# A change to a kernel

A Trainium2 kernel in raw Bass for eight cores. Each change is traced through the code before it is run; then its result is given, and at the end why.

## The inputs

From the reference program:

~~~python
D_MODEL = 2048
BATCH = 4
SEQ = 2048
DEPTH = 1
N_META = 16
S5_WIDTH = 1024
S5_GROUP = 16
S5_GROUPS = S5_WIDTH // S5_GROUP
S5_STATE = 64
N_DIR = 2
CONV_WIDTH = 1024
CONV_K = 3
FFN_HIDDEN = ((math.ceil(8 * D_MODEL / 3) + 255) // 256) * 256
IN_COLS = S5_WIDTH + 3 * CONV_WIDTH + 2 * D_MODEL
RMS_EPS = 1e-6
DT_MIN = 1e-3
DT_MAX = 1e-1
LAM_RE_MAX = -1e-4
kernel_name = 'hybrid_s5_shortconv_gated_encoder_block'
def setup_inputs(seed: int = 0) -> dict:
    key = jax.random.key(seed)
    ks = jax.random.split(key, 32)
    f32 = jnp.float32
    G, P, Q = S5_GROUPS, S5_STATE, S5_GROUP
    def nrm(k, shape, scale):
        return jax.random.normal(k, shape, f32) * scale
    x = nrm(ks[0], (BATCH, SEQ, D_MODEL), 1.0)
    meta = nrm(ks[1], (N_META, D_MODEL), 1.0)
    g_mix_pre = 1.0 + nrm(ks[2], (DEPTH, D_MODEL), 0.02)
    g_mix_post = 1.0 + nrm(ks[3], (DEPTH, D_MODEL), 0.02)
    g_ffn_pre = 1.0 + nrm(ks[4], (DEPTH, D_MODEL), 0.02)
    g_ffn_post = 1.0 + nrm(ks[5], (DEPTH, D_MODEL), 0.02)
    w_in = nrm(ks[6], (DEPTH, D_MODEL, IN_COLS), D_MODEL ** -0.5)
    gate_b = nrm(ks[7], (DEPTH, 2 * D_MODEL), 0.01)
    n_idx = jnp.arange(P, dtype=f32)
    lam_re = -0.5 + nrm(ks[8], (DEPTH, N_DIR, G, P), 0.01)
    lam_im = math.pi * n_idx + nrm(ks[9], (DEPTH, N_DIR, G, P), 0.01)
    log_dt = jax.random.uniform(ks[10], (DEPTH, N_DIR, G), f32,
                                math.log(DT_MIN), math.log(DT_MAX))
    b_re = nrm(ks[11], (DEPTH, N_DIR, G, P, Q), (2.0 * Q) ** -0.5)
    b_im = nrm(ks[12], (DEPTH, N_DIR, G, P, Q), (2.0 * Q) ** -0.5)
    c_re = nrm(ks[13], (DEPTH, N_DIR, G, Q, P), (2.0 * P) ** -0.5)
    c_im = nrm(ks[14], (DEPTH, N_DIR, G, Q, P), (2.0 * P) ** -0.5)
    d_skip = nrm(ks[15], (DEPTH, S5_WIDTH), 1.0)
    w_glu = nrm(ks[16], (DEPTH, S5_WIDTH, S5_WIDTH), S5_WIDTH ** -0.5)
    b_glu = nrm(ks[17], (DEPTH, S5_WIDTH), 0.01)
    w_s_up = nrm(ks[18], (DEPTH, S5_WIDTH, D_MODEL), S5_WIDTH ** -0.5)
    conv_w = nrm(ks[19], (DEPTH, CONV_K, CONV_WIDTH), CONV_K ** -0.5)
    conv_b = nrm(ks[20], (DEPTH, CONV_WIDTH), 0.01)
    w_c_up = nrm(ks[21], (DEPTH, CONV_WIDTH, D_MODEL), CONV_WIDTH ** -0.5)
    w_o = nrm(ks[22], (DEPTH, D_MODEL, D_MODEL), D_MODEL ** -0.5)
    w_ffn_in = nrm(ks[23], (DEPTH, D_MODEL, 2 * FFN_HIDDEN), D_MODEL ** -0.5)
    w_ffn_out = nrm(ks[24], (DEPTH, FFN_HIDDEN, D_MODEL), FFN_HIDDEN ** -0.5)
    return {'x': x, 'meta': meta, 'g_mix_pre': g_mix_pre, 'g_mix_post': g_mix_post,
            'g_ffn_pre': g_ffn_pre, 'g_ffn_post': g_ffn_post, 'w_in': w_in, 'gate_b': gate_b,
            'lam_re': lam_re, 'lam_im': lam_im, 'log_dt': log_dt, 'b_re': b_re, 'b_im': b_im,
            'c_re': c_re, 'c_im': c_im, 'd_skip': d_skip, 'w_glu': w_glu, 'b_glu': b_glu,
            'w_s_up': w_s_up, 'conv_w': conv_w, 'conv_b': conv_b, 'w_c_up': w_c_up,
            'w_o': w_o, 'w_ffn_in': w_ffn_in, 'w_ffn_out': w_ffn_out}
~~~

## The kernel

This version passes the check below. Parts that the changes do not touch are left out, as marked.

~~~python
import math
from contextlib import ExitStack
import numpy as np
import ml_dtypes
import concourse.bass as bass
import concourse.mybir as mybir
from concourse.ap import AP
from concourse.bass_utils import run_bass_kernel_spmd
F32 = mybir.dt.float32
BF16 = mybir.dt.bfloat16
I32 = mybir.dt.int32
ALU = mybir.AluOpType
AF = mybir.ActivationFunctionType
D = 2048
NTOK = 1024
NROW = 2080
NCH = 260
FFN = 5632
NFC = FFN // 128
TWO_PI = 2.0 * math.pi
SIN_S = 1.0 - 1e-5
MAGIC = 1.5 * 2.0 ** 23
NCORES = 8
LO = 16512
HI = 229376
NPOS = (130, 258)
HELD = (0, 2, 4)
LATE = (6, 8, 12, 14)
EARLY = (1, 3, 5, 7, 9, 10, 11, 13, 15)
TABLE_SET = {AF.Sqrt: "sqrt", AF.Exp: "exp", AF.Gelu_apprx_tanh: "gelu", AF.Sin: "silu", AF.Tanh: "silu", AF.Silu: "silu"}
def mk(v, dims, off=0):
    return AP(v.tensor, v.offset + off, [list(v.ap[0])] + [list(d) for d in dims])
class Op:
    def __init__(self, idx, eng, fns, cost, deps, prio, dma, slot, table, lag):
        self.idx, self.eng, self.fns, self.cost, self.deps = idx, eng, fns, cost, deps
        self.prio, self.dma, self.slot, self.table, self.lag = prio, dma, slot, table, lag
        self.is_output = False
class Sched:
    ENG = ("pe", "act", "dve", "pool", "sp")
    DMA_RATE = 330e3
    PIECE = 8
    BASE = {"A": 0, "S": 100000, "M": 300000}
    BASE_D = {"pe": 200000, "act": 50000, "dve": 50000, "pool": 50000, "sp": 50000}
    def __init__(self, nc, stack):
        self.nc, self.stack = nc, stack
        self.eng = {"pe": nc.tensor, "act": nc.scalar, "dve": nc.vector, "pool": nc.gpsimd, "sp": nc.sync}
        self.ops = []
        self.last_w, self.readers, self.seen = {}, {}, set()
        self.inherit, self.touch, self.tiles = {}, {}, []
        self.stream = "A"
        self.sub = None
    def tile(self, name, shape, dtype, addr):
        nbytes = int(np.prod(shape[1:])) * (2 if dtype == BF16 else 4)
        lo, hi = addr, addr + nbytes
        assert LO + hi <= HI, ("SBUF overflow", name, hi)
        assert name not in self.touch, name
        self.inherit[name] = [n for (n, a, b) in self.tiles if a < hi and lo < b]
        self.touch[name] = set()
        self.tiles.append((name, lo, hi))
        return self.nc.alloc_sbuf_tensor_at(name, list(shape), dtype, offset=LO + addr)
    def add(self, eng, fns, cost, reads, writes, dma=None, slot=None, table=None, lag=0.0, early=0):
        idx = len(self.ops)
        deps = set()
        for k in list(reads) + list(writes):
            tn = k[0] if isinstance(k, tuple) else k
            if k not in self.seen:
                self.seen.add(k)
                for n in self.inherit.get(tn, ()):
                    deps |= self.touch[n]
            if tn in self.touch:
                self.touch[tn].add(idx)
        for k in reads:
            if k in self.last_w:
                deps.add(self.last_w[k])
            if isinstance(k, tuple) and k[0] == "ps":
                for r in self.readers.get(k, ()):
                    if self.ops[r].eng != eng:
                        deps.add(r)
        for k in writes:
            rd = self.readers.get(k, ())
            deps.update(rd)
            if k in self.last_w and not rd:
                deps.add(self.last_w[k])
        for k in reads:
            self.readers.setdefault(k, []).append(idx)
        for k in writes:
            self.last_w[k] = idx
            self.readers[k] = []
        base = self.BASE_D[eng] if self.stream == "D" else self.BASE[self.stream]
        if eng == "pe" and self.stream == "S":
            base = -50000
        prio = ((base + self.sub if self.sub is not None else base) - early, idx)
        self.ops.append(Op(idx, eng, fns, cost, deps, prio, dma, slot, table, lag))
        return self.ops[-1]
    def order(self):
# ... lines 96 to 98 left out
        for o in self.ops:
            left[o.idx] = len(o.deps)
            for d in o.deps:
                users[d].append(o.idx)
        ready = {e: [] for e in self.ENG}
        at = [0.0] * n
        end = [0.0] * n
        for o in self.ops:
            if left[o.idx] == 0:
                ready[o.eng].append(o.idx)
        free = {e: 0.0 for e in self.ENG}
        dma_free = 0.0
        table = None
        out = []
        self.start_at = at
        while len(out) < n:
            best = None
            for e in self.ENG:
                if not ready[e]:
                    continue
                t = max(free[e], min(at[i] for i in ready[e]))
                i = min((i for i in ready[e] if at[i] <= t + 0.09), key=lambda i: self.ops[i].prio)
                t = max(t, at[i])
                if best is None or t < best[0]:
                    best = (t, i, e)
            t, i, e = best
            o = self.ops[i]
            ready[e].remove(i)
            cost = o.cost
            if o.table is not None and o.table != table:
                cost += 1.3
                table = o.table
            free[e] = t + cost
            if o.dma is not None:
                s = max(t + cost, dma_free)
                dma_free = s + o.dma / self.DMA_RATE
# ... lines 135 to 137 left out
            at[i] = t
            out.append(i)
            for u in users[i]:
                left[u] -= 1
                lat = 0.25 if self.ops[u].eng != e else 0.0 if e == "pe" else 0.08
                at[u] = max(at[u], end[i] + lat + self.ops[u].lag)
                if left[u] == 0:
                    ready[self.ops[u].eng].append(u)
        self.model_end = max(end)
        return out
    def emit(self):
        seq = self.order()
        sem = {e: self.stack.enter_context(self.nc.semaphore("s_" + e)) for e in self.ENG}
# ... lines 151 to 154 left out
        def wait(e, src, val):
            if src == e and e == "pe":
                return
            if src not in cnt:
                val = dcnt[src]
            if known[e].get(src, 0) >= val:
                return
            known[e][src] = val
            self.eng[e].wait_ge(sem[src] if src in cnt else dsem[src], val)
        for i in seq:
# ... lines 165 to 172 left out
            if o.dma is not None:
                if o.slot not in dsem:
                    dsem[o.slot] = self.stack.enter_context(self.nc.semaphore("d_" + o.slot))
# ... lines 176 to 188 left out
        self.n_sems = len(dsem) + len(cnt)
    def dma(self, q, out, in_, nbytes, slot, reads=(), writes=(), is_output=False, lag=0.0):
        o = self.add(q, [lambda e: e.dma_start(out=out, in_=in_)], 1.0 if q == "pool" else 0.4, reads, writes, dma=nbytes, slot=slot, lag=lag)
        o.is_output = is_output
    def mms(self, items, reads, writes, lag=0.0):
        def one(o, l, r, st, sp):
            return lambda e: e.matmul(o, lhsT=l, rhs=r, start=st, stop=sp)
        n = self.PIECE if self.stream == "D" else len(items)
        for i in range(0, len(items), n):
            part = items[i:i + n]
            self.add("pe", [one(*it[:5]) for it in part], sum(max(0.025, it[5] / 2400.0 + 0.0025) for it in part), reads, writes, lag=lag)
    def transposes(self, items, reads, writes, early=100000):
        def one(o, i, idn):
            return lambda e: e.transpose(out=o, in_=i, identity=idn)
        self.add("pe", [one(*it) for it in items], 0.08 * len(items), reads, writes, early=early)
    def act(self, out, in_, func, n, reads, writes, bias=0.0, scale=1.0, accum=None):
        ap = (not isinstance(bias, float)) + (not isinstance(scale, float))
        cost = 0.19 + 0.09 * ap + n / 1200.0 + (0.19 if accum is not None else 0.0)
        kw = {} if accum is None else {"accum_out": accum}
        if func == AF.Copy and isinstance(scale, float) and scale == 1.0:
            fn = lambda e: e.copy(out=out, in_=in_)
        elif isinstance(bias, float) and bias == 0.0:
            fn = lambda e: e.activation(out=out, in_=in_, func=func, scale=scale, **kw)
        else:
            fn = lambda e: e.activation(out=out, in_=in_, func=func, bias=bias, scale=scale, **kw)
        self.add("act", [fn], cost, reads, writes, table=TABLE_SET.get(func))
    def tt(self, out, a, b, op, n, reads, writes, f=1.0):
        self.add("dve", [lambda e: e.tensor_tensor(out=out, in0=a, in1=b, op=op)], (n * f + 151) / 960.0, reads, writes)
    def stt(self, out, in0, scalar, in1, op0, op1, n, reads, writes):
        self.add("dve", [lambda e: e.scalar_tensor_tensor(out=out, in0=in0, scalar=scalar, in1=in1, op0=op0, op1=op1)],
                 (n + 151) / 960.0, reads, writes)
    def ts(self, out, in0, s1, s2, op0, op1, n, reads, writes, f=0.5):
        if s2 is None:
            fn = lambda e: e.tensor_scalar(out=out, in0=in0, scalar1=s1, scalar2=None, op0=op0)
        else:
            fn = lambda e: e.tensor_scalar(out=out, in0=in0, scalar1=s1, scalar2=s2, op0=op0, op1=op1)
        self.add("dve", [fn], (n * f + 151) / 960.0, reads, writes)
    def scan(self, out, d0, d1, n, reads, writes):
        self.add("dve", [lambda e: e.tensor_tensor_scan(out=out, data0=d0, data1=d1, initial=0.0, op0=ALU.mult, op1=ALU.add)],
                 (2 * n + 151) / 960.0, reads, writes)
    def copy(self, out, in_, n, reads, writes, f=1.0):
        self.add("dve", [lambda e: e.tensor_copy(out=out, in_=in_)], (n * f + 151) / 960.0, reads, writes)
    def memset(self, out, val, reads, writes):
        self.add("dve", [lambda e: e.memset(out, val)], 0.07, reads, writes)
    def fill(self, out, val, reads, writes):
        self.add("pool", [lambda e: e.memset(out, val)], 0.15, reads, writes)
    def recip(self, out, in_, reads, writes):
        self.add("dve", [lambda e: e.reciprocal(out=out, in_=in_)], 0.17, reads, writes)
    def rsum(self, out, in_, reads, writes):
        self.add("dve", [lambda e: e.tensor_reduce(out=out, in_=in_, axis=mybir.AxisListType.X, op=ALU.add)], 0.17, reads, writes)
def build_nc():
    nc = bass.Bass("TRN2", target_bir_lowering=False)
    with ExitStack() as stack:
        S = Sched(nc, stack)
        _program(nc, S)
        S.emit()
    print("model", round(S.model_end, 1), "us,", S.n_sems, "semaphores")
    return nc
def _program(nc, S):
    def din(name, shape, dt=F32):
        return nc.dram_tensor(name, list(shape), dt, kind="ExternalInput").ap()
    def scratch(name, shape, dt):
        return nc.dram_tensor(name, list(shape), dt, kind="Internal").ap()
    xseq = din("xseq", [NROW, D])
# ... lines 253 to 258 left out
    gains_d = din("gains", [4, 128, D])
# ... lines 260 to 266 left out
    out_d = nc.dram_tensor("out", [NTOK, D], F32, kind="ExternalOutput").ap()
# ... lines 268 to 270 left out
    gs_d = scratch("gs_d", [16, 128, NTOK], F32)
    hs_d = scratch("hs_d", [NTOK, D], F32)
    ps = [nc.alloc_psum_tensor("ps%d" % i, [128, 512], F32) for i in range(8)]
    pools = {"s": [0, 1, 2, 3], "a": [4, 5], "t": [6, 7], "d": [4, 5, 6, 7], "all": list(range(8))}
    rr = {"s": 0, "a": 0, "t": 0, "d": 0, "all": 0}
    def bank(p):
        i = pools[p][rr[p] % len(pools[p])]
        rr[p] += 1
        return ps[i], ("ps", i)
    def flat(ap):
        n = len(ap.ap) - 1
        names = "abcdef"[:n]
        return ap.rearrange("p " + " ".join(names) + " -> p (" + " ".join(names) + ")")
    cb = S.tile("cb", [128, 464], BF16, 0)
    kpos = S.tile("kpos", [128, 260], F32, 928)
    vecs = S.tile("vecs", [128, 136], F32, 1984)
    hb = S.tile("hb", [128, 40], F32, 2528)
    small = S.tile("small", [128, 64], F32, 2688)
# ... lines 289 to 292 left out
    V_GB, V_BGLU, V_CW, V_CB, V_DSK = 0, 32, 40, 64, 72
    hT = S.tile("hT", [128, 16, 1026], BF16, 3072)
    XIN = [S.tile("xin%d" % i, [128, D], F32, a) for i, a in enumerate((35904, 44096, 52288, 197248))]
    xslot = lambda i: i if i < 4 else (i - 4) % 3
    gpre = S.tile("gpre", [128, D], F32, 60480)
    XS = [S.tile("xs%d" % i, [128, D], BF16, 68672 + 4096 * i) for i in range(2)]
    slot_of = lambda i: (0, 1, 4, 5)[i % 4] if i < 9 else i % 2 if i < 14 else i % 4
    wus = S.tile("wus", [128, 8, 16, 128], BF16, 76864)
    XSE = [S.tile("xs%d" % (4 + i), [128, D], BF16, 109632 + 4096 * i) for i in range(2)]
    XS = dict(enumerate(XS + [None, None] + XSE))
    hTf = S.tile("hTf", [128, 16, 512], BF16, 109632)
    ubuf = S.tile("ubuf", [128, 8, 8, 130], BF16, 126016)
    uedge = S.tile("uedge", [128, 8, 32], BF16, 142656)
    hTe = S.tile("hTe", [128, 16, 32], BF16, 143168)
    tiles = [("own", t) for t in range(6)] + [("edge", 0)] + [("own", t) for t in range(6, 8)] + [("far", t) for t in range(8)]
    def load_x(i):
        kind, t = tiles[i]
        xb, key = XIN[xslot(i)], ("xin%d" % xslot(i),)
        slot = "xin%d" % xslot(i)
        if kind == "edge":
            S.dma("sp", xb[0:16, :], xseq[0:16, :], 131072, slot, writes=[key + (0,)])
            S.dma("sp", xb[16:32, :], xseq[NROW - 16:NROW, :], 131072, slot, writes=[key + (1,)])
        else:
            r0 = 16 + 128 * t + (1024 if kind == "far" else 0)
            for h in range(2 if i == 3 else 1):
                c = slice(1024 * h, 1024 * h + 1024) if i == 3 else slice(0, D)
                S.dma("sp", xb[:, c], xseq[r0:r0 + 128, c], 524288 if i == 3 else 1048576, slot + "h" * h, writes=[key + (h,)] if i == 3 else [key + (0,), key + (1,)])
    g96 = S.tile("g96", [128, 128], F32, 208320)
    gpt = S.tile("gpt", [128, 128], BF16, 208832)
    expo = S.tile("expo", [128, 18 * 64], F32, 159808)
    lam = S.tile("lam_s", [128, 192], F32, 207552)
# ... lines 324 to 330 left out
    GP = [("gpt", q) for q in range(3)]
# ... lines 332 to 343 left out
    GPRE = [("gpre", w) for w in range(4)]
# ... lines 345 to 349 left out
    def norm(i):
        kind, t = tiles[i]
        P = 32 if kind == "edge" else 128
        xb, xk = XIN[xslot(i)], [("xin%d" % xslot(i), 0), ("xin%d" % xslot(i), 1)]
# ... lines 354 to 362 left out
        S.act(sc, sc, AF.Sqrt, 1, [ck], [ck], bias=1e-6, scale=1.0 / D)
# ... lines 364 to 396 left out
    def uproj(src, keys, j0, nj, far):
        off = 0 if far else 2
        for m in range(8):
            pb, pk = bank("a")
            w = 128 * nj
            S.mms([(pb[:, 0:w], wus[:, m, k, :], src[:, k, :], k == 0, k == 15, w) for k in range(16)],
                  [("wus", m)] + keys, [pk])
            S.act(ubuf[:, m, j0:j0 + nj, off:off + 128], pb[:, 0:w].rearrange("p (j n) -> p j n", j=nj), AF.Copy, w,
                  [pk], [("ubuf", m, j0 // 2 + q) for q in range(nj // 2)])
            if j0 + nj == 8:
                uout(m, far)
    def uout(m, far):
        S.dma("act", u_d[far, m], flat(ubuf[:, m, :, :]), 266240, "uo%d%d" % (far, m), reads=[("ubuf", m, q) for q in range(5)],
              writes=[("u_d", m, far)])
    def uedge_copy(far):
        src = mk(uedge[:], [[32, 8], [1, 8], [8, 2]], off=16 * far)
        dst = mk(ubuf[:], [[1040, 8], [130, 8], [1, 2]], off=128 * far)
        S.copy(dst, src, 128, ["uedge"], [("ubuf", m, 4) for m in range(8)])
# ... lines 415 to 440 left out
    S.stream = "S"
    for (dst, src, n, name) in ((lam, lam_d, 98304, "lam_s"), (vecs, vecs_d, 69632, "vecs"), (kpos, cf_d, 133120, "kpos")):
        S.dma("sp", dst[:], src, n, name, reads=[("small", 5)], writes=[name])
    tbK = S.tile("tbK", [128, 2, 18 * 64], F32, 146496)
    wtab = S.tile("wtab", [128, 2, 8 * 64], F32, 155712)
    sm = S.tile("sm", [128, 12, 64], F32, 208320)
    TT = [S.tile("tt%d" % i, [128, 18 * 64], F32, 172672 + 4608 * i) for i in range(6)]
    qi = S.tile("qi", [128, 18 * 64], I32, 172672 + 4608 * 6)
# ... lines 449 to 452 left out
    LRE, LIM, LDT = lam[:, 0:64], lam[:, 64:128], lam[:, 128:192]
    (s_lr, s_dt, s_ldt, s_th, s_zr, s_zi, s_den, s_t1, s_t2, s_t3, s_rho, s_phi) = range(12)
    def sv(i):
        return sm[:, i, :]
    def sk(i):
        return ("sm", i)
    NT = 18 * 64
    def range_reduce(r, x, q, n, keys):
        rk, xk, qk = keys
        S.ts(q, x, 1.0 / TWO_PI, None, ALU.mult, None, n, [xk], [qk])
        S.stt(r, q, -TWO_PI, x, ALU.mult, ALU.add, n, [qk, xk], [rk])
# ... lines 464 to 470 left out
    K_ = ["tt%d" % i for i in range(6)]
# ... lines 472 to 475 left out
    S.act(SS, T1, AF.Sin, NT, [K_[4]], [K_[2]], scale=SIN_S)
    S.act(T2, T1, AF.Abs, NT, [K_[4]], [K_[5]])
    S.act(CC, T2, AF.Sin, NT, [K_[5], ("small", 63)], [K_[3]], bias=halfpi, scale=-SIN_S)
    ARE, AIM = tbK[:, 0, :], tbK[:, 1, :]
# ... lines 480 to 500 left out
    WR, WI = wtab[:, 0, :], wtab[:, 1, :]
# ... lines 502 to 507 left out
    ASUM, WSUM = ARE[:, 512:1024], AIM[:, 512:1024]
# ... lines 509 to 515 left out
    S.stream = "A"
    for i in range(2, 4):
        XS[i] = S.tile("xs%d" % i, [128, D], BF16, 189056 + 4096 * i)
    for i in range(7, len(tiles)):
        stage_a(i)
    S.stream = "S"
    PT = S.tile("ptmp", [128, 2, 1024], F32, 159808)
    Wt = S.tile("Wt", [128, 2, 8, 128], BF16, 168000)
    M1 = [S.tile("M1_%d" % i, [128, 2, 8, 128], BF16, 172672 + 4096 * i) for i in range(2)]
    Mst = [S.tile("Mst%d" % i, [128, 2, 2, 4, 128], BF16, 180864 + 4096 * i) for i in range(2)]
    Vst = [S.tile("Vst%d" % i, [128, 2, 2, 4, 128], BF16, 189056 + 4096 * i) for i in range(2)]
    tA = S.tile("trA", [128, 1032], F32, 197248)
    tB = S.tile("trB", [128, 1032], F32, 201376)
    bsum = S.tile("bsum", [128, 2, 128], F32, 211392)
    PB = [S.tile("pB0", [128, 4, 128], F32, 205504), S.tile("pB1", [128, 4, 128], F32, 144192)]
    def prep1(b):
        p = b % 2
        pB, pk = PB[p], "pB%d" % p
# ... lines 534 to 542 left out
        BR, BI, CR, CI = range(4)
# ... lines 544 to 548 left out
        cs = lambda i: mk(bsum[:, i, :], [[16, 8], [0, 8], [1, 16]])
# ... lines 550 to 559 left out
    def prep2(b):
        p = b % 2
        WK = [("Wt", 0), ("Wt", 1)]
        MK = [("M1_%d" % p, 0), ("M1_%d" % p, 1)]
# ... lines 564 to 591 left out
    UB = [S.tile("Ub%d" % i, [128, 8, NCH], BF16, 57408 + 4160 * i) for i in range(2)]
    Xt = S.tile("Xt", [128, 2064], F32, 82112)
    Pt = S.tile("Pt", [128, 2064], F32, 82112 + 8256)
    Qt = S.tile("Qt", [128, 2064], F32, 82112 + 16512)
    CO = [S.tile("CO0", [128, 520], F32, 106880), S.tile("CO1", [128, 1032], F32, 108960)]
    SN = [S.tile("SN0", [128, 1040], F32, 113088), S.tile("SN1", [128, 2064], F32, 117248)]
    RH = [S.tile("RH0", [128, 520], F32, 125504), S.tile("RH1", [128, 1032], F32, 127584)]
    Gt = S.tile("Gt", [128, 2, 2, 4, 128], BF16, 131712)
    yt = S.tile("yt", [128, 8, 128], F32, 135808)
    GO = [S.tile("go%d" % i, [128, 8, 128], BF16, 139904 + 2048 * i) for i in range(2)]
    def load_u(b):
        ub = UB[b % 2]
        for far in range(2):
            for j in range(8):
                src = u_d[far, b].rearrange("(g c) (j n) -> j c g n", g=8, j=8)[j]
                S.dma("sp", ub[16 * j:16 * j + 16, :, 130 * far:130 * far + 130], src, 33280, "ub%d%d" % (far, b % 2), reads=[("u_d", b, far)],
                      writes=[("Ub%d" % (b % 2), j, far)])
    def ukeys(b):
        return [("Ub%d" % (b % 2), j, far) for j in range(8) for far in range(2)]
    def trig(b, d):
        NP = NPOS[d]
        W = 4 * NP
# ... lines 614 to 616 left out
        TK = [("trA", gq) for gq in range(4)]
# ... lines 618 to 626 left out
    def scan_stage(b, d):
        p = b % 2
        NP = NPOS[d]
        W = 4 * NP
# ... lines 631 to 643 left out
        XK = [("Xt", ri, gq) for ri in range(2) for gq in range(4)]
        PK = [("Pt", 0), ("Pt", 1)]
        SK = [("SN%d" % d, 0), ("SN%d" % d, 1)]
# ... lines 647 to 655 left out
        cs = mk(CO[d][:], [[0, 2], [NP, 4], [1, 128]], off=k0)
# ... lines 657 to 662 left out
    def out_stage(b):
# ... lines 664 to 669 left out
        for d in range(2):
# ... lines 671 to 676 left out
            for gq in range(4):
                for ri in range(2):
                    for hh in range(2):
# ... lines 680 to 683 left out
                        items.append((o(hh, gq), M1[p][r0:r1, ri, 4 * d + gq, :], g, False, d == 1 and ri == 1 and gq == 3, 64))
            S.mms(items, (ukeys(b) + [("Mst%d" % p, dd, hh) for dd in range(2) for hh in range(2)] if d == 0 else [])
                  + [("M1_%d" % p, 0), ("M1_%d" % p, 1), ("Gt", d)], [bs[0][1], bs[1][1]])
        for hh in range(2):
            v = flat(yt[:, 4 * hh:4 * hh + 4, :])
            S.tt(v, v, bs[hh][0][:], ALU.add, 512, [("yt", hh), bs[hh][1]], [("yt", hh)])
        go, gk = GO[b % 2], "go%d" % (b % 2)
        S.act(flat(go[:]), flat(yt[:]), AF.Gelu_apprx_tanh, 1024, [("yt", 0), ("yt", 1)], [gk])
        S.dma("act" if b == 7 else "sp", g_d[b], flat(go[:]), 262144, gk, reads=[gk], writes=[("g_d", b)])
    S.sub = 0
    prep1(0)
    prep2(0)
    S.sub = 9
# ... lines 697 to 699 left out
    for b in range(8):
        S.sub = 10 * (b + 1)
# ... lines 702 to 708 left out
        if b + 2 < 8:
            S.sub = 10 * (b + 1) + 15
            prep1(b + 2)
            prep2(b + 2)
    S.sub = None
    S.stream = "D"
    WR_ = [S.tile("wr%d" % i, [128, 16, 128], BF16, 35904 + 4096 * i) for i in range(3)]
    xcs = S.tile("xcs", [128, 1280], F32, 48192)
    vv = S.tile("vv", [128, NTOK], F32, 53312)
    cv = S.tile("cv", [128, 8, NTOK], BF16, 65728)
    ring = [0]
    def wload(src, k=16):
        i = ring[0] % 3
        ring[0] += 1
        S.dma("pool", flat(WR_[i][:, 0:k, :]), src, k * 65536, "wr%d" % i, writes=[("wr%d" % i,)])
        return WR_[i], ("wr%d" % i,)
    HT = [("hT", t, h) for t in range(8) for h in range(2)]
    HALO = [("hT", 8), ("hT", 9)]
    S3 = [(0, 342), (342, 684), (684, 1026)]
    def xmap(lo, hi):
        if hi <= 1024:
            return [(lo, hi)]
        return [(lo, 1024), (1024, 1026)]
    for j in range(8):
        for s in (0, 2):
            wb, wk = wload(w_in[8 + 8 * s + j])
            for (lo, hi) in S3:
                pb, pk = bank("d")
                S.mms([(pb[:, 0:hi - lo], wb[:, k, :], hT[:, k, lo:hi], k == 0, k == 15, hi - lo) for k in range(16)],
                      [wk] + HT + HALO, [pk])
                for (a, z) in xmap(lo, hi):
                    src, n = pb[:, a - lo:z - lo], z - a
                    dst = xcs[:, a + 128:z + 128] if a < 1024 else mk(xcs[:], [[1279, 2]])
                    key = ("xcs", lo, a)
                    if s == 0:
                        S.act(dst, src, AF.Copy, n, [pk], [key])
                    else:
                        S.tt(dst, dst, src, ALU.mult, n, [pk, key], [key])
        ZK = [("xcs", lo, a) for (lo, hi) in S3 for (a, z) in xmap(lo, hi)]
        S.act(xcs[:, 1:128], xcs[:, 1024:1151], AF.Copy, 127, ZK, [("xcs", "lo")])
        S.act(xcs[:, 1152:1279], xcs[:, 129:256], AF.Copy, 127, ZK, [("xcs", "hi")])
        ZK += [("xcs", "lo"), ("xcs", "hi")]
        w0, w1, w2 = [vecs[:, V_CW + 8 * q + j:V_CW + 8 * q + j + 1] for q in range(3)]
        cbias = vecs[:, V_CB + j:V_CB + j + 1]
        wb, wk = wload(w_in[16 + j])
        S.act(vv[:], xcs[:, 128:1152], AF.Identity, NTOK, ZK + ["vecs"], ["vv"], bias=cbias, scale=w1)
        S.stt(vv[:], xcs[:, 0:1024], w0, vv[:], ALU.mult, ALU.add, NTOK, ZK + ["vv", "vecs"], ["vv"])
        S.stt(vv[:], xcs[:, 256:1280], w2, vv[:], ALU.mult, ALU.add, NTOK, ZK + ["vv", "vecs"], ["vv"])
        for blk in range(2):
            cs = slice(512 * blk, 512 * blk + 512)
            pb, pk = bank("d")
            S.mms([(pb[:, 0:512], wb[:, k, :], hT[:, k, cs], k == 0, k == 15, 512) for k in range(16)], [wk] + HT, [pk])
            S.tt(cv[:, j, cs], pb[:], vv[:, cs], ALU.mult, 512, [pk, "vv"], [("cv", j, blk)])
    CV = [[("cv", j, blk) for j in range(8)] for blk in range(2)]
    TC = [S.tile("tc%d" % i, [128, 512], F32, 48192 + 2048 * i) for i in range(2)]
    YS = [S.tile("ys%d" % i, [128, 512], F32, 52352 + 2048 * i) for i in range(2)]
    KEEP = list(zip(TC + YS, ("tc0", "tc1", "ys0", "ys1")))
    for m in range(16):
        wc, wck = wload(w_c_up[m], 8)
        wg, wgk = wload(w_in[48 + m])
        for blk in range(2):
            cs = slice(512 * blk, 512 * blk + 512)
            pc, pck = bank("d")
            S.mms([(pc[:], wc[:, k, :], cv[:, k, cs], k == 0, k == 7, 512) for k in range(8)], [wck] + CV[blk], [pck])
            pg, pgk = bank("d")
            S.mms([(pg[:], wg[:, k, :], hT[:, k, cs], k == 0, k == 15, 512) for k in range(16)], [wgk] + HT, [pgk])
            kt, kk = KEEP[(2 * m + blk) % 4]
            S.act(kt[:], pg[:], AF.Tanh, 512, [pgk, "hb"], [kk], bias=hb[:, 16 + m:17 + m], scale=0.5)
            S.stt(kt[:], kt[:], 1.0, pc[:], ALU.add, ALU.mult, 512, [kk, pck], [kk])
            S.dma("sp", yc_d[m][:, cs], kt[:], 262144, kk, reads=[kk], writes=[("yc_d", m, blk)], lag=2.0)
    for e, m in enumerate(EARLY):
        wg, wgk = wload(w_in[32 + m])
        for blk in range(2):
            cs = slice(512 * blk, 512 * blk + 512)
            pg, pgk = bank("d")
            S.mms([(pg[:], wg[:, k, :], hT[:, k, cs], k == 0, k == 15, 512) for k in range(16)], [wgk] + HT, [pgk])
            kt, kk = KEEP[(2 * e + blk) % 4]
            S.act(kt[:], pg[:], AF.Tanh, 512, [pgk, "hb"], [kk], bias=hb[:, m:m + 1], scale=0.5)
            S.dma("sp", gs_d[m][:, cs], kt[:], 262144, kk, reads=[kk], writes=[("gs_d", m, blk)], lag=2.0)
    HOLD = [S.tile("hold%d" % i, [128, 512], F32, 65728 + 2048 * i if i < 4 else 207040 + 2048 * (i - 4)) for i in range(6)]
    for h, m in enumerate(HELD):
        wg, wgk = wload(w_in[32 + m])
        for blk in range(2):
            cs = slice(512 * blk, 512 * blk + 512)
            pg, pgk = bank("d")
            S.mms([(pg[:], wg[:, k, :], hT[:, k, cs], k == 0, k == 15, 512) for k in range(16)], [wgk] + HT, [pgk])
            S.act(HOLD[2 * h + blk][:], pg[:], AF.Tanh, 512, [pgk, "hb"], ["hold%d" % (2 * h + blk)], bias=hb[:, m:m + 1], scale=0.5)
    S.stream = "M"
    wgl = S.tile("wgl", [128, 8, 1024], BF16, 144000)
    for kq in range(4):
        S.dma("pool", flat(wgl[:, 2 * kq:2 * kq + 2, :]), w_glu[:, 2048 * kq:2048 * kq + 2048], 1048576, "wgl%d" % kq,
              reads=[("gs_d", EARLY[kq + 2], 0)], writes=[("wgl", kq)])
    gT = S.tile("gT", [128, 8, 8, 128], BF16, 160384)
    for b in range(8):
        for g8 in range(8):
            src = g_d[b].rearrange("(i c) (g n) -> g c i n", i=8, g=8)[g8]
            q = "sp" if b < 7 else ("sp", "act", "pool")[g8 % 3]
            S.dma(q, gT[16 * g8:16 * g8 + 16, b, :, :], src, 32768, "gT%d%s" % (b, q), reads=[("g_d", b)], writes=[("gT", b, g8)])
    GK = [("gT", b, g8) for b in range(8) for g8 in range(8)]
    g3 = S.tile("g3", [128, 8, NTOK], BF16, 180416)
    YR = [S.tile("yr%d" % i, [128, 512], F32, 196800 + 2048 * i) for i in range(5)]
    WS = [S.tile("ws%d" % i, [128, 8, 128], BF16, 35904 + 2048 * i) for i in range(5)]
    WG = [S.tile("wg%d" % i, [128, 16, 128], BF16, 46144 + 4096 * i) for i in range(2)]
    TS = [S.tile("tsm%d" % i, [128, 512], F32, 54336 + 2048 * i) for i in range(4)]
    mgd = S.tile("mgd", [128, 16, NTOK], BF16, 82112)
    GS = [S.tile("gs%d" % i, [128, NTOK], F32, 164032 + 4096 * i) for i in range(2)]
    gT2 = gT[:].rearrange("p b i n -> p b (i n)")
    WK = [("wgl", kq) for kq in range(4)]
    def glu(m, blk, pb, pk, ks):
        S.mms([(pb[:], wgl[:, k, 128 * m:128 * m + 128], gT2[:, k, 512 * blk:512 * blk + 512], k == 0, k == 7, 512) for k in ks],
              WK + [("gT", k, g8) for k in ks for g8 in range(8)], [pk])
    first = {}
    for q, i in enumerate((4, 5, 6, 7, 0, 1, 2, 3)):
        first[q] = (ps[i], ("ps", i))
        glu(q // 2, q % 2, *first[q], range(6))
    for m in range(8):
        for blk in range(2):
# ... lines 826 to 832 left out
            S.act(TS[ti][:], pb[:], AF.Tanh, 512, [pk, "hb"], ["tsm%d" % ti], bias=hb[:, 32 + m:33 + m], scale=0.5)
            S.stt(g3[:, m, 512 * blk:512 * blk + 512], TS[ti][:], 1.0, gT2[:, m, 512 * blk:512 * blk + 512], ALU.add, ALU.mult, 512,
                  ["tsm%d" % ti] + GK, [("g3", m, blk)])
    G3 = [("g3", m, blk) for m in range(8) for blk in range(2)]
    for m in range(16):
        wi, gi = m % 5, LATE.index(m) % 2 if m in LATE else 0
        late = [("gT", 7, g8) for g8 in range(8)]
        S.dma("pool", flat(WS[wi][:]), w_s_up[m], 524288, "ws%d" % wi, reads=late if 2 <= m < 5 else [], writes=["ws%d" % wi])
        if m in EARLY:
            ei = EARLY.index(m) % 2
            gs, gk = GS[ei], ("gs%d" % ei,)
            S.dma("sp", gs[:], gs_d[m], 524288, "gs%d" % ei, reads=[("gs_d", m, 0), ("gs_d", m, 1)], writes=[gk])
        elif m in LATE:
            S.dma("pool", flat(WG[gi][:]), w_in[32 + m], 1048576, "wg%d" % gi, reads=late if m in LATE[:2] else [], writes=["wg%d" % gi])
        for blk in range(2):
            yi = (2 * m + blk) % 5
            S.dma("sp", YR[yi][:], yc_d[m][:, 512 * blk:512 * blk + 512], 262144, "yr%d" % yi, reads=[("yc_d", m, blk)], writes=["yr%d" % yi])
        for blk in range(2):
            cs = slice(512 * blk, 512 * blk + 512)
            ti = (2 * m + blk) % 4
            t, tk = TS[ti], "tsm%d" % ti
            if m in EARLY:
                src, sk_ = gs[:, cs], gk
            elif m in HELD:
                hi = 2 * HELD.index(m) + blk
                src, sk_ = HOLD[hi][:], "hold%d" % hi
            else:
                pg, pgk = bank("all")
                S.mms([(pg[:], WG[gi][:, k, :], hT[:, k, cs], k == 0, k == 15, 512) for k in range(16)], ["wg%d" % gi] + HT, [pgk])
                S.act(t[:], pg[:], AF.Tanh, 512, [pgk, "hb"], [tk], bias=hb[:, m:m + 1], scale=0.5)
                src, sk_ = t[:], tk
            pc, pck = bank("all")
            S.mms([(pc[:], WS[wi][:, k, :], g3[:, k, cs], k == 0, k == 7, 512) for k in range(8)], ["ws%d" % wi] + G3, [pck])
            S.stt(t[:], src, 1.0, pc[:], ALU.add, ALU.mult, 512, [sk_, pck], [tk])
            yi = (2 * m + blk) % 5
            S.stt(mgd[:, m, cs], t[:], 0.5, YR[yi][:], ALU.mult, ALU.add, 512, [tk, "yr%d" % yi], [("mgd", m, blk)])
    at_wo = lambda q: (73920, 78016, 65728, 69824)[q] if q < 4 else 114880 + 4096 * (q - 4)
    WO = [S.tile("wo%d" % q, [128, 4, 512], BF16, at_wo(q)) for q in range(16)]
    for nb in range(4):
        for kq in range(4):
            q = 4 * nb + kq
            after = ([("gs_d", EARLY[-3 + min(kq, 1)], 1)], [("g3", kq, 0)], [("mgd", 12 + kq, 0)], [("mgd", 15, 1)])[nb]
            S.dma("pool", flat(WO[q][:]), w_o[nb][:, 2048 * kq:2048 * kq + 2048], 1048576, "wo%d" % q, reads=after, writes=["wo%d" % q])
    gpost = S.tile("gpost", [128, D], F32, 164032)
    gfpre = S.tile("gfpre", [128, D], F32, 172224)
    S.dma("sp", gpost[:], gains_d[1], 1048576, "gpost", writes=["gpost"])
    S.dma("sp", gfpre[:], gains_d[2], 1048576, "gfpre", reads=[("mgd", 15, 0)], writes=["gfpre"])
    OS = [S.tile("os%d" % i, [128, D], F32, a) for i, a in enumerate((180416, 188608, 56384, 35904, 44096))]
    xr = S.tile("xr", [128, D], F32, 196800)
    XG = [S.tile("xg%d" % i, [128, D], BF16, a) for i, a in enumerate((204992, 52288))]
    hN = S.tile("hN", [128, 16, NTOK], BF16, 3072)
    ssq = S.tile("ssq", [128, 48], F32, 209088)
    sg = S.tile("sg", [128, 32], F32, 209280)
    sqo = S.tile("sqo", [128, 512], BF16, 209408)
    def rnorm(dst, dk, src, srck, bias):
        S.act(dst, src, AF.Sqrt, 1, srck, [dk], bias=bias, scale=1.0 / D)
        S.recip(dst, dst, [dk], [dk])
    def project(t, nb):
        os_, ok = OS[t % 5], "os%d" % (t % 5)
        pb, pk = bank("all")
        S.mms([(pb[:], mgd[:, k, 128 * t:128 * t + 128], WO[4 * nb + k // 4][:, k % 4, :], k == 0, k == 15, 512) for k in range(16)],
              ["wo%d" % (4 * nb + kq) for kq in range(4)] + [("mgd", m, t // 4) for m in range(16)], [pk])
        S.act(sqo[:], pb[:], AF.Square, 512, [pk], ["sqo", ("ssq", t, nb)], accum=ssq[:, 4 * t + nb:4 * t + nb + 1])
        S.tt(os_[:, 512 * nb:512 * nb + 512], pb[:], gpost[:, 512 * nb:512 * nb + 512], ALU.mult, 512, [pk, "gpost"], [(ok, nb)])
    def load_r(t):
        for h in range(2):
            hc = slice(1024 * h, 1024 * h + 1024)
            S.dma("sp", xr[:, hc], xseq[16 + 128 * t:144 + 128 * t, hc], 524288, "xr%d" % h, writes=[("xr", h)])
    load_r(0)
    def finish(t):
        os_, ok = OS[t % 5], "os%d" % (t % 5)
        xg, xk = XG[(t + 1) % 2], "xg%d" % ((t + 1) % 2)
        OK = [(ok, nb) for nb in range(4)]
        r1, r1k = sg[:, 2 * t:2 * t + 1], ("sg", 2 * t)
        r2, r2k = sg[:, 2 * t + 1:2 * t + 2], ("sg", 2 * t + 1)
        S.rsum(r1, ssq[:, 4 * t:4 * t + 4], [("ssq", t, nb) for nb in range(4)], [r1k])
        rnorm(r1, r1k, r1, [r1k], 4e-6)
        for h in range(2):
            hc = slice(1024 * h, 1024 * h + 1024)
            S.stt(os_[:, hc], os_[:, hc], r1, xr[:, hc], ALU.mult, ALU.add, 1024, OK[2 * h:2 * h + 2] + [r1k, ("xr", h)], OK[2 * h:2 * h + 2])
        if t + 1 < 8:
            load_r(t + 1)
        S.dma("sp", hs_d[128 * t:128 * t + 128, :], os_[:], 1048576, ok, reads=OK, writes=[("hs_d", t)])
        S.act(xg[:], os_[:], AF.Square, D, OK, [xk, r2k], accum=r2)
        rnorm(r2, r2k, r2, [r2k], 1e-6)
        S.stt(xg[:], os_[:], r2, gfpre[:], ALU.mult, ALU.mult, D, OK + [r2k, "gfpre"], [xk])
        for h in range(2):
            pb, pk = bank("all")
            pv = pb[:].bitcast(BF16)
            S.transposes([(pv[:, k * 128:(k + 1) * 128], xg[:, (8 * h + k) * 128:(8 * h + k + 1) * 128], identb) for k in range(8)],
                         [xk, "cb"], [pk], early=0)
            src = pv.rearrange("p (a b) -> p a b", a=8)
            dst = hN[:, 8 * h:8 * h + 8, 128 * t:128 * t + 128]
            if h == 0:
                S.act(dst, src, AF.Copy, 1024, [pk], [("hN", t, h)])
            else:
                S.copy(dst, src, 1024, [pk], [("hN", t, h)], f=0.5)
    for nb in range(4):
        for t in range(5):
            project(t, nb)
    for t in range(8):
        if t >= 3 and t + 2 < 8:
            for nb in range(4):
                project(t + 2, nb)
        finish(t)
    WF = [S.tile("wf%d" % i, [128, 16, 128], BF16, 35904 + 4096 * i) for i in range(5)]
    SG = [S.tile("sgt%d" % i, [128, 512], F32, 56384 + 2048 * i) for i in range(4)]
    agr = S.tile("agr", [128, NFC, NTOK], BF16, 64576)
    fr = [0]
    def fload(src):
        i = fr[0] % 5
        fr[0] += 1
        S.dma("pool", flat(WF[i][:]), src, 1048576, "wf%d" % i, writes=[("wf%d" % i,)])
        return WF[i], ("wf%d" % i,)
    HN = [[("hN", t, h) for t in range(4 * blk, 4 * blk + 4) for h in range(2)] for blk in range(2)]
    for mi in range(NFC):
        wg, wgk = fload(w_fi[mi])
        wu, wuk = fload(w_fi[NFC + mi])
        for blk in range(2):
            cs = slice(512 * blk, 512 * blk + 512)
            pg, pgk = bank("all")
            S.mms([(pg[:], wg[:, k, :], hN[:, k, cs], k == 0, k == 15, 512) for k in range(16)], [wgk] + HN[blk], [pgk])
            pu, puk = bank("all")
            S.mms([(pu[:], wu[:, k, :], hN[:, k, cs], k == 0, k == 15, 512) for k in range(16)], [wuk] + HN[blk], [puk])
            ti = (2 * mi + blk) % 4
            S.act(SG[ti][:], pg[:], AF.Silu, 512, [pgk], ["sgt%d" % ti])
            S.tt(agr[:, mi, cs], pu[:], SG[ti][:], ALU.mult, 512, [puk, "sgt%d" % ti], [("agr", mi, blk)])
    WFO = [S.tile("wfo%d" % i, [128, 11, 512], BF16, 154688 + 11264 * i) for i in range(4)]
    gp2a = S.tile("gp2a", [128, 1536], F32, 199744)
    gp2b = S.tile("gp2b", [128, 512], F32, 205888)
    S.dma("sp", gp2a[:], gains_d[3][:, 0:1536], 786432, "gp2a", writes=["gp2a"])
    S.dma("sp", gp2b[:], gains_d[3][:, 1536:2048], 262144, "gp2b", writes=["gp2b"])
    facc = S.tile("facc", [128, 8, 1536], F32, 3072)
    HSA = [S.tile("hsa0", [128, 1536], F32, 52224), None]
    HSB = [S.tile("hsb0", [128, 512], F32, 58368), S.tile("hsb1", [128, 512], F32, 209280)]
    STG = [S.tile("stg%d" % i, [128, 512], F32, 60416 + 2048 * i) for i in range(2)]
    fs = S.tile("fs", [128, 48], F32, 208000)
    sqj = S.tile("sqj", [128, 512], BF16, 208256)
    def evac(t, nb, pb, pk):
        S.act(sqj[:], pb[:], AF.Square, 512, [pk], ["sqj", ("fs", t, nb)], accum=fs[:, 4 * t + nb:4 * t + nb + 1])
        if nb < 3:
            S.tt(facc[:, t, 512 * nb:512 * nb + 512], pb[:], gp2a[:, 512 * nb:512 * nb + 512], ALU.mult, 512, [pk, "gp2a"], [("facc", t, nb)])
        else:
            S.tt(STG[t % 2][:], pb[:], gp2b[:], ALU.mult, 512, [pk, "gp2b"], ["stg%d" % (t % 2)])
    def fomm(t, kc, pb, pk):
        S.mms([(pb[:], agr[:, 11 * kc + k, 128 * t:128 * t + 128], WFO[kc][:, k, :], kc == 0 and k == 0, kc == 3 and k == 10, 512)
               for k in range(11)], [("wfo%d" % kc,)] + [("agr", 11 * kc + k, t // 4) for k in range(11)], [pk])
    for nb in range(4):
        for kc in range(4):
            S.dma("pool", flat(WFO[kc][:]), w_fo[4 * kc + nb], 11 * 262144, "wfo%d" % kc,
                  reads=[("agr", 14 + 6 * kc, 0)] if nb == 0 else [], writes=[("wfo%d" % kc,)])
            if nb == 3:
                continue
            if kc == 0:
                bs = [(ps[t], ("ps", t)) for t in range(8)]
            for t in range(8):
                fomm(t, kc, *bs[t])
                if kc == 3:
                    evac(t, nb, *bs[t])
    HSA[1] = S.tile("hsa1", [128, 1536], F32, 199744)
    def load_h(t):
        i = t % 2
        S.dma("sp", HSA[i][:], hs_d[128 * t:128 * t + 128, 0:1536], 786432, "hsa%d" % i, reads=[("hs_d", t)], writes=["hsa%d" % i])
        S.dma("sp", HSB[i][:], hs_d[128 * t:128 * t + 128, 1536:2048], 262144, "hsb%d" % i, reads=[("hs_d", t)], writes=["hsb%d" % i])
    load_h(0)
    load_h(1)
    for t in range(8):
        i = t % 2
        pb, pk = ps[t], ("ps", t)
# ... lines 1002 to 1004 left out
        r, rk = fs[:, 32 + t:33 + t], ("fs", 32 + t)
        S.rsum(r, fs[:, 4 * t:4 * t + 4], [("fs", t, nb) for nb in range(4)], [rk])
        rnorm(r, rk, r, [rk], 1e-6)
        rows = slice(128 * t, 128 * t + 128)
        for c in range(3 if t == 7 else 1):
            lo, hi = (512 * c, 512 * c + 512) if t == 7 else (0, 1536)
            FK = [("facc", t, nb) for nb in range(lo // 512, hi // 512)]
            S.stt(facc[:, t, lo:hi], facc[:, t, lo:hi], r, HSA[i][:, lo:hi], ALU.mult, ALU.add, hi - lo, FK + [rk, "hsa%d" % i], FK)
            S.dma("act" if c == 1 else "sp", out_d[rows, lo:hi], facc[:, t, lo:hi], 512 * (hi - lo), "out%d" % c, reads=FK, is_output=True)
        sgk, st = "stg%d" % i, STG[i]
        S.stt(st[:], st[:], r, HSB[i][:], ALU.mult, ALU.add, 512, [sgk, rk, "hsb%d" % i], [sgk])
        S.dma("act" if t == 7 else "sp", out_d[rows, 1536:2048], st[:], 262144, "outb%d" % i, reads=[sgk], is_output=True)
        if t + 2 < 8:
            load_h(t + 2)
def _consts():
    r = np.arange(128)
    ii, jj = r[:, None] // 16, r[None, :] // 16
    cb = np.zeros((128, 464), np.float32)
    cb[:, 0:128] = np.eye(128)
    for p in (0, 64, 96):
        cb[p:p + 16, 128:144] = np.eye(16)
    cb[:, 144:208] = np.concatenate([np.eye(64), np.eye(64)], 0)
    cb[:, 208:336] = (jj >= ii)
    cb[:, 336:464] = (ii >= jj)
    cf = np.arange(NCH, dtype=np.float32)
    return np.ascontiguousarray(np.broadcast_to(cf[None, :], (128, NCH))), cb.astype(ml_dtypes.bfloat16)
def _blocks(w, n):
    k, c = w.shape[0] // 128, w.shape[1] // n
    return np.ascontiguousarray(np.asarray(w).reshape(k, 128, c, n).transpose(2, 1, 0, 3)).reshape(c, 128, k * n)
def _core_inputs(inp, b, half, shared):
# ... lines 1035 to 1038 left out
    if half == 0:
        xseq = np.concatenate([meta, perm(x[:1024]), perm(x[1024:]), z16], 0)
        od = (0, 1)
    else:
        xseq = np.concatenate([z16, perm(x[1024:][::-1]), perm(x[:1024][::-1]), meta[::-1]], 0)
        od = (1, 0)
    lam = np.zeros((128, 3, 8, 2, 4), np.float32)
    pB = np.zeros((8, 128, 4, 2, 4, 16), np.float32)
    src = [np.asarray(inp[k])[0] for k in ("lam_re", "lam_im", "log_dt", "b_re", "b_im", "c_re", "c_im")]
# ... lines 1048 to 1059 left out
    def fm(v):
        return np.asarray(v, np.float32).reshape(-1, 128).T
# ... lines 1062 to 1070 left out
    vecs[:, 72:136] = np.tile(np.asarray(inp["d_skip"][0]).reshape(64, 16).T, (8, 1))
# ... lines 1072 to 1074 left out
_NC_CACHE = {}
# ... lines 1076 to 1104 left out
~~~

## The check

Each version is built for the chip and then run in the instruction-level simulator with its race detector on. The run must end, and the outputs must be finite and agree with the reference within bounds. A version can fail by a data race, a semaphore race, a deadlock, NaN or inf, wrong values, a read of memory that it has not written, or a refusal by the build. The simulator fills memory that was never written with NaN and refuses most reads of bytes that still belong to an earlier tile.

## Change 1, to the kernel above

~~~diff
--- before.py
+++ after.py
@@ -49,14 +49,20 @@
         self.inherit, self.touch, self.tiles = {}, {}, []
         self.stream = "A"
         self.sub = None
-    def tile(self, name, shape, dtype, addr):
+    def region(self, name, lo, hi):
+        self.inherit[name] = [n for (n, a, b) in self.tiles if a < hi and lo < b]
+        self.touch[name] = set()
+        self.tiles.append((name, lo, hi))
+    def tile(self, name, shape, dtype, addr, parts=None):
         nbytes = int(np.prod(shape[1:])) * (2 if dtype == BF16 else 4)
         lo, hi = addr, addr + nbytes
         assert LO + hi <= HI, ("SBUF overflow", name, hi)
         assert name not in self.touch, name
-        self.inherit[name] = [n for (n, a, b) in self.tiles if a < hi and lo < b]
-        self.touch[name] = set()
-        self.tiles.append((name, lo, hi))
+        if parts is None:
+            self.region(name, lo, hi)
+        else:
+            for i in range(parts[1]):
+                self.region("%s%d" % (parts[0], i), lo + i * nbytes // parts[1], lo + (i + 1) * nbytes // parts[1])
         return self.nc.alloc_sbuf_tensor_at(name, list(shape), dtype, offset=LO + addr)
     def add(self, eng, fns, cost, reads, writes, dma=None, slot=None, table=None, lag=0.0, early=0):
         idx = len(self.ops)
@@ -810,7 +816,7 @@
     WS = [S.tile("ws%d" % i, [128, 8, 128], BF16, 35904 + 2048 * i) for i in range(5)]
     WG = [S.tile("wg%d" % i, [128, 16, 128], BF16, 46144 + 4096 * i) for i in range(2)]
     TS = [S.tile("tsm%d" % i, [128, 512], F32, 54336 + 2048 * i) for i in range(4)]
-    mgd = S.tile("mgd", [128, 16, NTOK], BF16, 82112)
+    mgd = S.tile("mgd", [128, 8, 16, 128], BF16, 82112, parts=("mg", 8))
     GS = [S.tile("gs%d" % i, [128, NTOK], F32, 164032 + 4096 * i) for i in range(2)]
     gT2 = gT[:].rearrange("p b i n -> p b (i n)")
     WK = [("wgl", kq) for kq in range(4)]
@@ -865,21 +871,23 @@
             S.mms([(pc[:], WS[wi][:, k, :], g3[:, k, cs], k == 0, k == 7, 512) for k in range(8)], ["ws%d" % wi] + G3, [pck])
             S.stt(t[:], src, 1.0, pc[:], ALU.add, ALU.mult, 512, [sk_, pck], [tk])
             yi = (2 * m + blk) % 5
-            S.stt(mgd[:, m, cs], t[:], 0.5, YR[yi][:], ALU.mult, ALU.add, 512, [tk, "yr%d" % yi], [("mgd", m, blk)])
+            four = lambda v: v.rearrange("p (a n) -> p a n", a=4)
+            S.stt(mgd[:, 4 * blk:4 * blk + 4, m, :], four(t[:]), 0.5, four(YR[yi][:]), ALU.mult, ALU.add, 512, [tk, "yr%d" % yi],
+                  [("mg%d" % (4 * blk + i), m) for i in range(4)])
     at_wo = lambda q: (73920, 78016, 65728, 69824)[q] if q < 4 else 114880 + 4096 * (q - 4)
     WO = [S.tile("wo%d" % q, [128, 4, 512], BF16, at_wo(q)) for q in range(16)]
     for nb in range(4):
         for kq in range(4):
             q = 4 * nb + kq
-            after = ([("gs_d", EARLY[-3 + min(kq, 1)], 1)], [("g3", kq, 0)], [("mgd", 12 + kq, 0)], [("mgd", 15, 1)])[nb]
+            after = ([("gs_d", EARLY[-3 + min(kq, 1)], 1)], [("g3", kq, 0)], [("mg0", 12 + kq)], [("mg4", 15)])[nb]
             S.dma("pool", flat(WO[q][:]), w_o[nb][:, 2048 * kq:2048 * kq + 2048], 1048576, "wo%d" % q, reads=after, writes=["wo%d" % q])
     gpost = S.tile("gpost", [128, D], F32, 164032)
     gfpre = S.tile("gfpre", [128, D], F32, 172224)
     S.dma("sp", gpost[:], gains_d[1], 1048576, "gpost", writes=["gpost"])
-    S.dma("sp", gfpre[:], gains_d[2], 1048576, "gfpre", reads=[("mgd", 15, 0)], writes=["gfpre"])
+    S.dma("sp", gfpre[:], gains_d[2], 1048576, "gfpre", reads=[("mg0", 15)], writes=["gfpre"])
     OS = [S.tile("os%d" % i, [128, D], F32, a) for i, a in enumerate((180416, 188608, 56384, 35904, 44096))]
-    xr = S.tile("xr", [128, D], F32, 196800)
-    XG = [S.tile("xg%d" % i, [128, D], BF16, a) for i, a in enumerate((204992, 52288))]
+    XR = [S.tile("xr%d" % i, [128, D], F32, a) for i, a in enumerate((196800, 82112))]
+    XG = [S.tile("xg%d" % i, [128, D], BF16, a) for i, a in enumerate((204992, 52288, 98496))]
     hN = S.tile("hN", [128, 16, NTOK], BF16, 3072)
     ssq = S.tile("ssq", [128, 48], F32, 209088)
     sg = S.tile("sg", [128, 32], F32, 209280)
@@ -888,20 +896,24 @@
         S.act(dst, src, AF.Sqrt, 1, srck, [dk], bias=bias, scale=1.0 / D)
         S.recip(dst, dst, [dk], [dk])
     def project(t, nb):
-        os_, ok = OS[t % 5], "os%d" % (t % 5)
+        oi = 3 if t == 7 else t % 5
+        os_, ok = OS[oi], "os%d" % oi
         pb, pk = bank("all")
-        S.mms([(pb[:], mgd[:, k, 128 * t:128 * t + 128], WO[4 * nb + k // 4][:, k % 4, :], k == 0, k == 15, 512) for k in range(16)],
-              ["wo%d" % (4 * nb + kq) for kq in range(4)] + [("mgd", m, t // 4) for m in range(16)], [pk])
+        S.mms([(pb[:], mgd[:, t, k, :], WO[4 * nb + k // 4][:, k % 4, :], k == 0, k == 15, 512) for k in range(16)],
+              ["wo%d" % (4 * nb + kq) for kq in range(4)] + [("mg%d" % t, m) for m in range(16)], [pk])
         S.act(sqo[:], pb[:], AF.Square, 512, [pk], ["sqo", ("ssq", t, nb)], accum=ssq[:, 4 * t + nb:4 * t + nb + 1])
         S.tt(os_[:, 512 * nb:512 * nb + 512], pb[:], gpost[:, 512 * nb:512 * nb + 512], ALU.mult, 512, [pk, "gpost"], [(ok, nb)])
     def load_r(t):
         for h in range(2):
             hc = slice(1024 * h, 1024 * h + 1024)
-            S.dma("sp", xr[:, hc], xseq[16 + 128 * t:144 + 128 * t, hc], 524288, "xr%d" % h, writes=[("xr", h)])
+            S.dma("sp", XR[t % 2][:, hc], xseq[16 + 128 * t:144 + 128 * t, hc], 524288, "xr%d%d" % (t % 2, h), writes=[("xr%d" % (t % 2), h)])
     load_r(0)
+    load_r(1)
     def finish(t):
-        os_, ok = OS[t % 5], "os%d" % (t % 5)
-        xg, xk = XG[(t + 1) % 2], "xg%d" % ((t + 1) % 2)
+        oi = 3 if t == 7 else t % 5
+        os_, ok = OS[oi], "os%d" % oi
+        xi = (1, 0, 1, 0, 2, 1, 0, 2)[t]
+        xg, xk = XG[xi], "xg%d" % xi
         OK = [(ok, nb) for nb in range(4)]
         r1, r1k = sg[:, 2 * t:2 * t + 1], ("sg", 2 * t)
         r2, r2k = sg[:, 2 * t + 1:2 * t + 2], ("sg", 2 * t + 1)
@@ -909,9 +921,9 @@
         rnorm(r1, r1k, r1, [r1k], 4e-6)
         for h in range(2):
             hc = slice(1024 * h, 1024 * h + 1024)
-            S.stt(os_[:, hc], os_[:, hc], r1, xr[:, hc], ALU.mult, ALU.add, 1024, OK[2 * h:2 * h + 2] + [r1k, ("xr", h)], OK[2 * h:2 * h + 2])
-        if t + 1 < 8:
-            load_r(t + 1)
+            S.stt(os_[:, hc], os_[:, hc], r1, XR[t % 2][:, hc], ALU.mult, ALU.add, 1024, OK[2 * h:2 * h + 2] + [r1k, ("xr%d" % (t % 2), h)], OK[2 * h:2 * h + 2])
+        if t + 2 < 8:
+            load_r(t + 2)
         S.dma("sp", hs_d[128 * t:128 * t + 128, :], os_[:], 1048576, ok, reads=OK, writes=[("hs_d", t)])
         S.act(xg[:], os_[:], AF.Square, D, OK, [xk, r2k], accum=r2)
         rnorm(r2, r2k, r2, [r2k], 1e-6)
@@ -935,14 +947,15 @@
             for nb in range(4):
                 project(t + 2, nb)
         finish(t)
-    WF = [S.tile("wf%d" % i, [128, 16, 128], BF16, 35904 + 4096 * i) for i in range(5)]
+    WF = [S.tile("wf%d" % i, [128, 16, 128], BF16, a) for i, a in enumerate((52288, 35904, 40000, 44096, 48192, 90304, 94400, 164032, 168128))]
     SG = [S.tile("sgt%d" % i, [128, 512], F32, 56384 + 2048 * i) for i in range(4)]
     agr = S.tile("agr", [128, NFC, NTOK], BF16, 64576)
     fr = [0]
     def fload(src):
-        i = fr[0] % 5
+        n = fr[0]
+        i = (5, 6, 3, 4, 7, 8)[n] if n < 6 else (n - 6) % 5
         fr[0] += 1
-        S.dma("pool", flat(WF[i][:]), src, 1048576, "wf%d" % i, writes=[("wf%d" % i,)])
+        S.dma("pool", flat(WF[i][:]), src, 1048576, "wf%d" % i, reads=[("hN", 2, 0)] if n < 6 else [], writes=[("wf%d" % i,)])
         return WF[i], ("wf%d" % i,)
     HN = [[("hN", t, h) for t in range(4 * blk, 4 * blk + 4) for h in range(2)] for blk in range(2)]
     for mi in range(NFC):
~~~

### Trace

1. The diff in order.
 - `region` is added and `tile` gains `parts`: one allocation can register several named byte ranges in `inherit`/`touch`/`tiles`.
 - `mgd` becomes `[128, 8, 16, 128]` at 82112, registered as `mg0`..`mg7`.
 - The final merge `S.stt` writes four token tiles at once, with keys `("mg%d", m)`.
 - The `after` keys of `WO` nb 2 and 3, and the `gfpre` read, are renamed.
 - `xr` becomes `XR` (196800 and 82112); `XG` gets a third tile at 98496.
 - `project`: OS index 3 for t=7, reads of `mgd[:, t, k, :]`.
 - `load_r` alternates two buffers; `load_r(1)` is added after `load_r(0)`; `finish` loads t+2.
 - `finish` picks xg through `(1, 0, 1, 0, 2, 1, 0, 2)`.
 - `WF` grows to nine tiles; `fload` uses 5, 6, 3, 4, 7, 8 for the first six loads, which also read `("hN", 2, 0)`.

2. Region arithmetic. `nbytes` = 8*16*128*2 = 32768, so each part is 4096 bytes: mg0 82112..86208, mg1 ..90304, mg2 ..94400, mg3 ..98496, mg4 ..102592, mg5 ..106688, mg6 ..110784, mg7 ..114880. In the tensor, index a of the first free dimension starts at 4096*a bytes. The names match the bytes. The end equals the old end and meets `wo4` at 114880.

3. Does the merge write the right bytes, legally? For m=0, blk=0 the output is `mgd[:, 0:4, 0, :]`, step 2048 elements over 4, run 128. `four` makes `[P, 4, 128]` of `t` and of `YR`. Token 128a+n goes to tile a, column n. For m=15, blk=1 it is tiles 4..7, row 15. The inputs are fp32 in SBUF, all operands start at partition 0, and partitions come from dim 0 alone. `project` takes `mgd[:, t, k, :]` as a `[128, 128]` stationary operand, equal to the former `128t` columns. Values agree. Keys `("mg%d" % t, m)` for sixteen m are all written by these merges.

4. Renamed waits. `("mg0", 12 + kq)` is written by the blk 0 merge of m=12+kq; `("mg4", 15)` by blk 1 of m=15; `("mg0", 15)` by blk 0 of m=15. Each is the same operation as before.

5. What does `XR[1]` overlap? It takes 82112..90304, exactly mg0 and mg1, among older tiles. Its `inherit` therefore names `mg0` and `mg1`. The dependencies are not computed at the `tile` call, but in `add` at the first use of a key: `if k not in self.seen: ... deps |= self.touch[n]`. `touch` holds only operations added so far.

6. When is the key first used? The program runs `load_r(0)`, `load_r(1)`, then the definition of `finish`, and only later `for nb in range(4): for t in range(5): project(t, nb)`. At `load_r(1)`, with keys `("xr1", 0)` and `("xr1", 1)`, `touch["mg0"]` contains the sixteen blk 0 merges and the `WO`/`gfpre` DMAs that read mg0 keys. No `project` matmul exists yet. The two 512 KiB DMAs thus wait for the writers of mg0 and mg1, but not for their readers.

7. Could the other direction be ordered, the matmul held against the DMA? `project(0, 0)` reads `("mg0", 0..15)`. Those keys are already in `seen`, and inheritance would look only at tiles registered before mg0, which `xr1` is not. `last_w[("mg0", m)]` is the merge, since the DMA writes `("xr1", h)`. The other reads are `wo0..3`; the write is a PSUM bank. No edge to the DMA arises. The same holds for `project(1, nb)` and mg1.

8. Could an incidental chain order them? All eight calls `project(0, 0..3)` and `project(1, 0..3)` read these regions, the nb=3 ones late because `wo12`..`wo15` wait for `("mg4", 15)`. The DMA sits on SP with a lower idx than every SP DMA of `finish`, and within stream M priority is (300000, idx). It becomes ready when the blk 0 merge of m=15 and the mg0-key-reading DMAs have ended. The first SP operation that waits on any project result is the `hs_d` store in `finish(0)`, which itself follows the DMA in idx and becomes ready much later, after `project(0, 3)`, the sum and both stts. `order` and `emit` are partly left out, but the printed `add` gives no dependency between the pair, and `wait` acts on a source value. The tensor queue waits for neither `xr1` semaphore before these matmuls. The first reader of `("xr1", h)` is DVE in `finish(1)`.

9. So for t=0, nb=0: PE reads 82112..86208 as bf16 merged activations while an SP DMA writes fp32 rows of `xseq` there with nothing between them. The Trainium skill's page "Trainium Architecture — The Big Picture" says engines run in parallel and synchronize only through semaphores; its DMA page says the completion semaphore is the ordering available. Neither side has such a wait here. If the DMA lands first, the projection would take in foreign bits, so wrong numbers would follow too, but the unordered pair comes before them.

10. Does `XR[0]` have the same question? 196800..204992 overlaps YR tiles, whose writers and readers were all added before `load_r(0)`; it closes. `load_r(2)` and later use keys already read by the stts of `finish`, so `readers` orders them.

11. `XG[2]` at 98496..102592 is mg4. Its first use is in `finish(4)`, added after `project(4, 0..3)`; `touch["mg4"]` holds those readers. This one closes, unlike step 6.

12. OS index 3 for t=7: `project(7, nb)` is added at loop t=5, after `finish(3)` read and stored os3; the keys `("os3", nb)` carry those readers. Closed.

13. `WF`: wf5 90304 and wf6 94400 lie on mg2 and mg3, first loaded after all projections. wf7 and wf8 lie on gpost, 164032..172224, also finished in the list. wf3 and wf4 lie on os4, used by t=4 only. Loads n=0 and n=1 use wf5 and wf6; `agr` is registered after them, and its first write comes after mi=0's matmuls, so it inherits those readers. `WFO` from 154688 inherits wf7 and wf8. n=6 goes to wf0 at 52288 and inherits xg1. n=9 returns to wf3, ordered by its key. Closed.

14. Weighing: layout, renamed keys, xg, OS and WF all close. The prefetch `load_r(1)` onto mg0/mg1, added before their readers, has no edge to `project(0, *)` and `project(1, *)` in either direction, on any schedule. The forecast is that the race detector would report an SP DMA write against tensor reads of SBUF, ahead of any comparison of values.

Verdict before the run: it fails with a data race (chance of passing: 3 in 100).

### Result

The version failed with a data race.

~~~text
RaceCondition: Single-core race (core 0)
WRITE(xr1_169) without proper synchronization with prior op READ(mgd_142) which is PE instruction #4897, but this WRITE is only synchronized with PE instructions through #4896. The current op is SDMA packets on HWDGE queue of SP (qSPDynamicHW) engines 0,1,2,3,4,5,6,7,8,9,10,11,12,13,14,15 (#322 on engine 0).
Prior Instruction I-8864 :  PE Matmult out=[dt.float32@ps0_set:[[512, 128], [1, 512]]] in=[dt.bfloat16@wo0_145_set:[[2048, 128], [1, 512]], dt.bfloat16@mgd_142_set:[[16384, 128], [1, 128]]] start_tensor_calc=True stop_tensor_calc=False tile_size=(128, 128) tile_position=(0, 0) 
Current Instruction I-8971 :  SP DMACopy out=[dt.float32@xr1_169_set:[[2048, 128], [1, 1024]]] in=[dt.float32@xseq_set+294912:[[2048, 128], [1, 1024]]] queue=qSPDynamicHW mode=Copy oob_is_err=True cce_op=AluOpType.bypass single_packet=False ant_dge_precooked=True  update:S[d_xr10]+=16
~~~

## Trying a fix

Steps 6 to 9 found this: WRITE(xr1_169) is `load_r(1)`, slot `xr10`, and READ(mgd_142), PE #4897 into ps0 with wo0, is a first `project` matmul. The write waits only through #4896. `load_r(1)` must be added after the projections of t=0 and t=1.

~~~diff
--- before.py
+++ after.py
@@ -909,5 +909,4 @@
             S.dma("sp", XR[t % 2][:, hc], xseq[16 + 128 * t:144 + 128 * t, hc], 524288, "xr%d%d" % (t % 2, h), writes=[("xr%d" % (t % 2), h)])
     load_r(0)
-    load_r(1)
     def finish(t):
         oi = 3 if t == 7 else t % 5
@@ -943,4 +942,5 @@
         for t in range(5):
             project(t, nb)
+    load_r(1)
     for t in range(8):
         if t >= 3 and t + 2 < 8:
~~~

At its new place `touch["mg0"]` and `touch["mg1"]` hold all eight matmul groups that read those bytes, so both halves of the load inherit them. It still precedes `finish(0)`, which loads t=2 into the other buffer, and `finish(1)`, its reader. No bytes or semaphores are added, and the dependencies stay acyclic. A hidden fault in the new `WF` or `XG` places is the remaining risk; their first uses follow the old readers in the printed code. Chance of passing: 92 in 100.

The patched version passed the check.

The run confirms that the moved `load_r(1)` removes the race, and the check found no other fault behind it; the patched version was not run on a chip. The patch cures the fault and keeps both `XR` buffers. It gives up the overlap of the t=1 load with the projections on mg0 and mg1. The h=0 half also waits for mg1's readers, whose bytes it does not touch, because `tile` records both names for `xr1`.

## Why change 1 failed

The deciding rule is in the code: `add` takes `self.touch[n]` as a snapshot at a key's first use. A chip would be harmed too: the Trainium skill says that engines synchronize only through semaphores, so x rows can replace activations before the late nb=3 matmuls read them. Before the change the single `xr` at 196800 lay outside `mgd`.

The trace in hindsight. The forecast was right. Steps 6 and 7 decided it, and both hold.

Step 8 is false in "The first SP operation that waits on any project result is the `hs_d` store in `finish(0)`". `load_r(2)` is added before that store, writes `("xr0", h)` and waits for the two stts that use `project` results.

Step 13 is false in "its first write comes after mi=0's matmuls". The write of `("agr", 0, 0)` follows only the blk 0 matmuls; those of blk 1 are added later. Bytes from 90304 on are first reached by row mi=12, so the closure holds, and the patched version passed with these places unchanged.

Step 8 partly rested on `order` and `emit`, partly left out; the message settles the missing wait.

To carry over. When a tile is laid over bytes of an older tile in a scheduler that gathers inherited dependencies at a key's first use, check each key of the new tile. Every read or write through the older tile of the bytes that the key covers must be added before that key's first use, or be ordered by another dependency.
